# A change to a kernel

A Trainium2 kernel in Tile. Each change is traced through the code before it is run; then its result is given, and at the end why.

## The inputs

From the reference program:

~~~python
D_MODEL = 1024
BATCH = 1
SEQ = 256
DEPTH = 1
GRID_W = 64
CTX_LEN = 256
MIX_WIDTH = D_MODEL // 2
HEAD_DIM = 64
GQA_HEADS = MIX_WIDTH // HEAD_DIM
GQA_KV_HEADS = GQA_HEADS // 4
NA_HEADS = MIX_WIDTH // HEAD_DIM
NA_WIN_ROWS = 8
NA_WIN_COLS = 16
FOURIER_WIDTH = MIX_WIDTH
FOURIER_GROUPS = 4
FOURIER_GROUP_DIM = FOURIER_WIDTH // FOURIER_GROUPS
CONV_WIDTH = MIX_WIDTH
CONV_KERNEL = 31
N_BRANCHES = 4
N_EXPERTS = 16
N_EXPERT_GROUPS = 4
EXPERTS_PER_GROUP = N_EXPERTS // N_EXPERT_GROUPS
TOP_K = 2
EXPERT_FF = D_MODEL // 2
Q_BLOCK = 128
ROPE_THETA = 10000.0
EPS = 1e-6
ATTN_SCALE = HEAD_DIM ** -0.5
GQA_Q_WIDTH = GQA_HEADS * HEAD_DIM
GQA_KV_WIDTH = GQA_KV_HEADS * HEAD_DIM
NA_WIDTH = NA_HEADS * HEAD_DIM
PROJ_SIZES = (GQA_Q_WIDTH, GQA_KV_WIDTH, GQA_KV_WIDTH, NA_WIDTH, NA_WIDTH, NA_WIDTH,
              FOURIER_WIDTH, 2 * CONV_WIDTH, N_BRANCHES * D_MODEL)
PROJ_SPLITS = tuple(int(v) for v in np.cumsum(PROJ_SIZES)[:-1])
DEPTH_2 = 2
AAA_LORA = 64
def setup_inputs(seed=0):
    out = dict(first_inputs(seed))
    for name, value in second_inputs(seed + 1).items():
        if name != "x":
            out[name + "_2"] = value
    return out
def setup_inputs(seed=0):
    import zlib
    import numpy as np
    out = dict(_drawn_inputs(seed))
    spreads = {}
    factors = {'norm1_g': 4.086,
     'q_norm_g': 4.741,
     'k_norm_g': 8.0,
     'na_rpb': 8.0,
     'conv_b': 4.76,
     'conv_norm_g': 6.525,
     'ada_b_2': 3.993,
     'rw_w1_2': 8.0,
     'rw_w2_2': 8.0,
     'rw_a0_2': 5.172,
     'rw_a1_2': 5.127,
     'rw_a2_2': 4.966,
     'rw_kk_2': 8.0,
     'rw_ka_2': 8.0,
     'rw_gn_g_2': 7.905,
     'rw_gn_b_2': 6.078,
     'kv_ada_w_2': 7.07,
     'kv_ada_b_2': 8.0,
     'kv_knorm_2': 33.1,
     'fx_qnorm_2': 33.011,
     'moe_bgrp_2': 7.682,
     'moe_bexp_2': 5.97}
    for name, (base, spread) in spreads.items():
        noise = np.random.default_rng([zlib.crc32(name.encode()), seed]).standard_normal(out[name].shape)
        drawn = base * np.exp(spread * noise) if base else spread * noise
        out[name] = __import__('jax').numpy.asarray(drawn.astype(out[name].dtype))
    for name, factor in factors.items():
        out[name] = (out[name] * factor).astype(out[name].dtype)
    return out
~~~

## The kernel

This version passes the check below. Parts that the changes do not touch are left out, as marked.

~~~python
import itertools
import math
from contextlib import ExitStack, contextmanager
import numpy as np
import concourse.bass as bass
import concourse.tile as tile
from concourse import mybir
from concourse._compat import with_exitstack
FT = mybir.dt.float32
FR = mybir.dt.float32r
I32 = mybir.dt.int32
AF = mybir.ActivationFunctionType
OP = mybir.AluOpType
AX = mybir.AxisListType
ET = mybir.EngineType
NEG = -1.0e30
# ... lines 17 to 23 stand in the diff
BATCH2, STATIC2 = 32, 2
# ... lines 25 to 31 stand in the diff
def tile_keys():
    keys = [("mod", i) for i in range(12)] + [("win", i) for i in range(16)] + [("nab",)]
    keys += [("wb", n) for n in range(4)] + [("wo", i) for i in range(2)]
    keys += [("m1", e, i) for e in range(16) for i in range(3)]
    keys += [("ada", l, i) for l in range(2) for i in range(12)] + [("kva", i) for i in range(4)]
    keys += [("kr", i) for i in range(4)] + [("v", i) for i in range(4)]
    keys += [("lora1",), ("lora2",), ("lora3",)]
    keys += [("rwo", i) for i in range(2)] + [("kvw", i) for i in range(4)]
    keys += [("wqg", i) for i in range(4)] + [("fwo", i) for i in range(2)]
    keys += [("m2", l, e, i) for l in range(2) for e in range(32) for i in range(3)]
    return keys
KEYS = tile_keys()
INDEX = {k: i for i, k in enumerate(KEYS)}
def rows(w, k):
    n = w.shape[-1]
    return np.ascontiguousarray(w.reshape(k, 128, n).transpose(1, 0, 2)).reshape(128, k * n)
def gate_up(g, u, n):
    s = np.stack([g.reshape(4, 128, n, 512 // n), u.reshape(4, 128, n, 512 // n)], axis=3)
    return s.transpose(1, 0, 2, 3, 4).reshape(128, 4096)
def na_bias(rpb):
    t = np.arange(256)
    r, c = t // 64, t % 64
    st = np.clip(c - 8, 0, 48)
    dr = r[None, :] - r[:, None] + 7
    dc = c[None, :] - c[:, None] + 15
    ok = (c[None, :] >= st[:, None]) & (c[None, :] < st[:, None] + 16)
    b = rpb[:, dr, np.clip(dc, 0, 30)]
    b = np.where(ok[None], b, np.float32(NEG))
    return b.reshape(8, 2, 128, 256).transpose(2, 0, 1, 3).reshape(128, 4096)
def pack_tile(key, a):
    kind = key[0]
    s = slice(512 * key[-1], 512 * key[-1] + 512) if len(key) > 1 else None
    if kind == "mod":
        return rows(a["w_mod"][0][:, s], 8)
    if kind == "win":
        lo, hi = WIN_COLS[key[1]]
        return rows(a["w_in"][0][:, lo:hi], 8)
    if kind == "nab":
        return na_bias(a["na_rpb"][0])
    if kind == "wb":
        w = a["w_branch"][0, key[1]]
        if key[1] == 0:
            w = w.reshape(2, 4, 64, 1024).transpose(1, 0, 2, 3).reshape(512, 1024)
        return np.concatenate([rows(w[:, :512], 4), rows(w[:, 512:], 4)], axis=1)
    if kind == "wo":
        return rows(a["w_out"][0][:, s], 8)
    if kind == "m1":
# ... lines 79 to 87 left out
    if kind in ("kr", "v"):
        w, s = a["rw_rkv_2"][0], slice(256 * key[1], 256 * key[1] + 256)
        return rows(np.concatenate([w[1][:, s], w[0][:, s]], axis=1) if kind == "kr" else w[2][:, s], 8)
    if kind == "lora1":
        return rows(np.concatenate([a["rw_w1_2"][0], a["rw_a1_2"][0], a["rw_g1_2"][0]], axis=1), 8)
# ... lines 93 to 111 left out
    if kind == "m2":
# ... lines 113 to 115 left out
        r = slice(512 * i, 512 * i + 512)
        return gate_up(a["moe_wgate_2"][l, e][r], a["moe_wup_2"][l, e][r], 128 // BATCH2)
    raise KeyError(key)
def col(v):
    v = np.asarray(v)
    return v.reshape(-1, 128).T
# ... lines 122 to 130 left out
def pack_features(a):
    parts = []
    for k, w in PF_ITEMS:
        if k == "w_router":
            v = rows(a["w_router"], 8)
        elif k == "r2":
            v = np.concatenate([rows(np.concatenate([a["moe_wgrp_2"][l], a["moe_wexp_2"][l]], axis=1), 8)
                                for l in range(2)], axis=1)
        elif k in ("kn", "qn"):
            v = np.tile((a["kv_knorm_2"] if k == "kn" else a["fx_qnorm_2"][0]).reshape(64, 1), (2, 1))
        elif k == "ln":
            v = np.stack([a["ln_g_2"], a["ln_b_2"]], axis=2).reshape(64, 128).T
        elif k == "final":
            v = col(a["final_norm_g"])
        elif k == "kvf":
            v = rows(a["kv_w_2"][:, 2048:], 8)
        else:
            v = col(a[k])
        assert v.shape == (128, w), (k, v.shape)
        parts.append(v)
    return np.ascontiguousarray(np.concatenate(parts, axis=1))
PB_ITEMS = [("q_norm_g", 64), ("k_norm_g", 64), ("router_bias", 16), ("rb0", 36), ("rb1", 36),
            ("kv_fb_2", 16)]
PB_AT, _n = {}, 0
for _k, _w in PB_ITEMS:
    PB_AT[_k] = (_n, _n + _w)
    _n += _w
PB_N = _n
PR_ITEMS = ["final", "lng0", "lnb0", "lng1", "lnb1", "lng2", "lnb2",
            "lng3", "lnb3"]
def pack_rows(a):
    small = []
    for k, w in PB_ITEMS:
        if k in ("rb0", "rb1"):
            l = int(k[-1])
            v = np.concatenate([a["moe_bgrp_2"][l], a["moe_bexp_2"][l]])
        else:
            v = a[k].reshape(-1)
        assert v.shape == (w,), (k, v.shape)
        small.append(v)
    small = np.ascontiguousarray(np.concatenate(small)[None])
    rw = np.stack([a["rw_kk_2"][0], a["rw_ka_2"][0], a["rw_rk_2"][0].reshape(-1)])
    rw = np.ascontiguousarray(rw.reshape(3, 4, 256).transpose(1, 0, 2))
    big = [a["final_norm_g"]]
    for l in range(2):
        for i in range(2):
            big += [a["ln_g_2"][l, i], a["ln_b_2"][l, i]]
    return small, np.ascontiguousarray(np.stack(big)), rw
CS_AT = {}
def constants():
# ... lines 181 to 187 stand in the diff
        v = np.asarray(v, np.float64).reshape(128, -1).astype(np.float32)
# ... lines 189 to 207 stand in the diff
    add("fold", np.stack([q == 0, q == 1], axis=1))
    add("eps", np.broadcast_to(np.array([[1e-6, 1e-5, 64e-5, 1.0]]), (128, 4)))
    t = np.arange(256)
    inv = np.float32(10000.0) ** (-np.arange(16, dtype=np.float32) / np.float32(16))
    ang = np.concatenate([(t // 64).astype(np.float32)[:, None] * inv,
                          (t % 64).astype(np.float32)[:, None] * inv], axis=1)
    sp = lambda v: v.reshape(2, 128, 32).transpose(1, 0, 2)
    add("cos", sp(np.cos(ang)))
    add("sin", sp(np.sin(ang)))
    hs = (np.arange(32)[:, None] % 16) == np.arange(16)[None, :]
    add("onehot", np.concatenate([hs] * 4))
    cst = [np.ascontiguousarray(np.concatenate(v, axis=1)) for v in sets]
    w = 2 * np.pi * (np.outer(t, t) % 256) / 256
    f256 = np.concatenate([np.cos(w), np.sin(w)], axis=1)
    w = 2 * np.pi * (np.outer(p, p) % 128) / 128
    sc = 1.0 / math.sqrt(256 * 128)
    dft = np.concatenate([f256[:128], f256[128:], np.cos(w) * sc, -np.sin(w) * sc], axis=1)
    return *cst, np.ascontiguousarray(dft.astype(np.float32))
CST, CSR, DFT = constants()
class Kernel:
    def __init__(self, ctx, tc, io):
        self.tc, self.nc, self.io = tc, tc.nc, io
        nc = self.nc
        pool = lambda name, bufs, **k: ctx.enter_context(tc.tile_pool(name=name, bufs=bufs, **k))
        self.p1 = pool("keep", 1)
        self.pr = pool("ring", RING)
        self.pp = pool("psum", 8, space=bass.MemoryType.PSUM)
        ctx.enter_context(tc.manual_schedule())
        self.cst = self.p1.tile([128, CST.shape[1]], FT, name="cst")
        self.pf = self.p1.tile([128, PF_N], FT, name="pf")
        self.pb = self.p1.tile([128, PB_N], FT, name="pb")
        nc.scalar.dma_start(self.pf, io["pf"])
        nc.scalar.dma_start(self.cst, io["cst"])
        nc.gpsimd.dma_start(self.pb, io["pb"].to_broadcast([128, PB_N]))
        self.x = self.p1.tile([128, 2, 1024], FT, name="x")
        nc.scalar.dma_start(self.x, io["x"].rearrange("(t p) d -> p t d", p=128))
        self.ident = self.c("ident")
        self.rc = self.p1.tile([128, 16], FT, name="rc")
        self.par = 0
        self.xT = []
        self.pools, self.folds, self.line, self.raw, self.ready = {}, [], [], [], []
        self.later = []
        self.more, self.n_more, self.turn = None, 0, 0
    @contextmanager
    def work(self, phase):
        with ExitStack() as st:
            for size, n in zip(SIZES, POOLS[phase]):
                self.pools[size] = st.enter_context(self.tc.tile_pool(name=f"{phase}{size}", bufs=n))
            self.n_more = MORE.get(phase, 0)
            if self.n_more:
                self.more = st.enter_context(self.tc.tile_pool(name=f"{phase}ring", bufs=self.n_more))
# ... lines 259 to 264 left out
            self.more, self.n_more, self.turn = None, 0, 0
    def c(self, name):
        i, a, b = CS_AT[name]
        return (self.csr if i else self.cst)[:, a:b]
# ... lines 269 to 271 left out
    def b(self, name):
        a, b = PB_AT[name]
        return self.pb[:, a:b]
    def t(self, n, dt=FT):
        size = min(v for v in SIZES if v >= n)
        x = self.pools[size].tile([128, size], dt, name=f"w{size}", tag="w")
        return x[:, :n]
    def bank(self):
        return self.pp.tile([128, 512], FT, name="bank", tag="bank")
    def mm(self, out, lhsT, rhs, start=True, stop=True, **k):
        self.nc.tensor.matmul(out, lhsT, rhs, start=start, stop=stop, **k)
    def tr(self, out, x):
        self.nc.tensor.transpose(out, x, self.ident)
    def copy(self, out, x, eng=None):
        if eng is None:
            self.par ^= 1
            eng = "vs"[self.par]
        if eng == "v":
            self.nc.vector.tensor_copy(out, x)
        elif eng == "s":
            self.nc.scalar.activation(out, x, AF.Copy)
        else:
            self.nc.gpsimd.tensor_copy(out, x)
    def ring(self, half=False, dt=FT):
        if half or not self.more:
            pool = self.pr
        elif self.halves and (self.line or self.raw or self.ready):
            pool = self.more
        else:
            pool = self.pr if self.turn < RING else self.more
# ... lines 302 to 312 left out
    def parts(self, out, x, sub=None):
        self.copy(out[0], x, "s")
# ... lines 315 to 341 left out
    def dense3(self, key, h, width, out, side=None, nk=8):
# ... lines 343 to 354 left out
        for c, p in enumerate(banks):
            out(c, p)
    def affine(self, out, x, a, b, eng=None):
        if eng is None:
            self.par ^= 1
            eng = "vs"[self.par]
# ... lines 361 to 367 left out
    def prepare_mod(self, names, dst):
# ... lines 369 to 371 left out
        for i, n in enumerate(names):
            nc.scalar.activation(cs[:, :, i], self.f(n), AF.Silu)
        return cs
    def matvec(self, key, cs, outs):
# ... lines 376 to 387 left out
        self.copy(m, p, "s" if self.line else "v")
        def fold():
# ... lines 390 to 392 left out
            for v, (out, bias) in enumerate(outs):
# ... lines 394 to 408 left out
    def ada_tile(self, l, i):
        s = slice(48 * l + 4 * i, 48 * l + 4 * i + 4)
        self.matvec(("ada", l, i), self.cs2, [(self.ada[:, s], self.f("ada_b_2")[:, s])])
    def kva_tile(self, i):
        s = slice(4 * i, 4 * i + 4)
# ... lines 414 to 437 left out
    def spread(self, out, v, plus=0.0, by=1.0):
        for h in range(2):
            p = self.bank()
            for kk in range(4):
                self.mm(p[:, 128 * kk:128 * kk + 128],
                        v[:, 4 * h + kk:4 * h + kk + 1].to_broadcast([128, 128]), self.ident)
            if by == 1.0 and plus == 0.0:
                self.copy(out[:, 512 * h:512 * h + 512], p)
            else:
                self.nc.vector.tensor_scalar(out[:, 512 * h:512 * h + 512], p, plus, by, op0=OP.add, op1=OP.mult)
    def row(self, name, queue=None):
        x = self.t(1024)
        i = PR_ITEMS.index(name)
        (queue or self.nc.gpsimd).dma_start(x, self.io["pr"][i:i + 1].to_broadcast([128, 1024]))
        return x
    def transpose_to(self, out, x, tt, a=None, b=None):
        for h in range(2):
# ... lines 455 to 459 left out
            if a is None:
                self.copy(dst, p.rearrange("p (k n) -> p k n", k=4))
# ... lines 462 to 465 left out
    def features(self, x):
        y = [self.t(1024, FR), self.t(1024, FR)]
        for i, p in enumerate(self.transposed(x)):
# ... lines 469 to 515 left out
    def fold_router(self, w, n, A, B, out, plus=None):
        w = w.rearrange("p (k n) -> p k n", k=8)
        p = self.bank()
        for kk in range(8):
            self.mm(p[:, :n], B[:, kk:kk + 1].to_broadcast([128, 128]), w[:, kk, :], kk == 0, kk == 7)
# ... lines 521 to 524 left out
        self.nc.gpsimd.tensor_mul(w, w, A[:, :, None].to_broadcast([128, 8, n]))
# ... lines 526 to 533 left out
        for tt in range(2):
# ... lines 535 to 541 left out
    def dense(self, key, hT, width, out, tts=(0, 1), nk=8):
        t = self.w(*key).rearrange("p (k n) -> p k n", k=nk)
        for tt in tts:
# ... lines 545 to 549 left out
    def head_ss(self, p, n, out):
        sq = self.t(n * 64)
        self.nc.scalar.activation(sq, p, AF.Square)
        self.nc.vector.reduce_sum(out, sq.rearrange("p (h d) -> p h d", d=64), axis=AX.X)
    def rope_tables(self, g, scale):
# ... lines 555 to 561 left out
        ge = g2[:, None, :, 0].to_broadcast([128, 2, 32])
        go = g2[:, None, :, 1].to_broadcast([128, 2, 32])
# ... lines 564 to 573 left out
    def rope(self, x, r, tables, tt, n):
# ... lines 575 to 577 left out
        nc.vector.tensor_mul(xv, xv, r[:, :, None].to_broadcast([128, n, 64]))
# ... lines 579 to 582 left out
        nc.vector.tensor_mul(y4[:, :, :, 0], x4[:, :, :, 1], s4[:, None, :, 0].to_broadcast([128, n, 32]))
        nc.vector.tensor_mul(y4[:, :, :, 1], x4[:, :, :, 0], s4[:, None, :, 1].to_broadcast([128, n, 32]))
        nc.gpsimd.tensor_mul(xv, xv, gc[:, tt][:, None, :].to_broadcast([128, n, 64]))
        nc.vector.tensor_add(x, x, y)
    def attention_unit(self, qT, kT, j, v_at, yT, bias=None):
        nc = self.nc
        P = {}
        for tt in range(2):
            banks = [self.bank(), self.bank()]
            for a in range(2):
                s = slice(64 * a, 64 * a + 64)
                self.mm(banks[a], qT[s, j, 128 * tt:128 * tt + 128], kT(a, j))
            for a in range(2):
# ... lines 596 to 599 left out
                nc.vector.tensor_reduce(st[:, 0:1], p, axis=AX.X, op=OP.max, negate=True)
# ... lines 601 to 609 left out
        for a in range(2):
            PT[a] = self.t(1024).rearrange("p (c n) -> p c n", c=4)
            for tt in range(2):
# ... lines 613 to 616 left out
                self.copy(PT[a][:, :, 128 * tt:128 * tt + 128], p.rearrange("p (c n) -> p c n", c=4),
# ... lines 618 to 625 left out
    def mixer(self, x):
# ... lines 627 to 629 left out
        for tt in range(2):
# ... lines 631 to 655 left out
        for k, (m, o) in enumerate(((self.modx, 0), (self.modc, 8))):
# ... lines 657 to 668 left out
        def turned(k, out, scale=None):
# ... lines 670 to 673 left out
            if scale is None:
                self.copy(out, q)
            else:
                nc.scalar.activation(out, q, AF.Copy, scale=scale)
        def gkv(c, p):
            self.copy(kraw[:, c], p[:, :128], "v")
            self.copy(vg[:, c], p[:, 128:256], "s")
            self.head_ss(p[:, :128], 2, ss[:, 16 + 2 * c:18 + 2 * c])
        def to_nkT(c, p):
            k = self.t(512)
            self.copy(k, p)
            self.later.append(lambda: turned(k, nkT[:, :, 128 * c:128 * c + 128]))
        q = self.t(1024).rearrange("p (t n) -> p t n", t=2)
        def gq(tt, p):
            self.copy(q[:, tt], p, "v")
# ... lines 689 to 694 left out
        for tt in range(2):
            self.rope(q[:, tt], ss[:, 8 * tt:8 * tt + 8], tq, tt, 8)
        for c in range(4):
# ... lines 698 to 700 left out
            else:
                kv = kraw[:, c].rearrange("p (h d) -> p h d", d=64)
                nc.vector.tensor_mul(kv, kv, r[:, :, None].to_broadcast([128, 2, 64]))
                nc.gpsimd.tensor_mul(kv, kv, self.b("k_norm_g")[:, None, :].to_broadcast([128, 2, 64]))
        self.dense3(("win", 3), hT + cT, 512, to_nkT)
        self.dense3(("win", 4), hT + cT, 512, lambda c, p: self.copy(nv[:, c], p))
        cT.clear()
        gqT = four()
        for tt in range(2):
# ... lines 710 to 715 left out
            self.copy(gqT[:, :, 128 * tt:128 * tt + 128], p.rearrange("p (j n) -> p j n", j=4))
# ... lines 717 to 720 left out
        self.copy(gkT, p)
# ... lines 722 to 756 left out
        def fourier():
            y[2] = four(FR), four(FR)
            for g in range(4):
# ... lines 760 to 764 left out
                self.copy(m, p)
# ... lines 766 to 773 left out
        def taps():
            order = [15] + [t for t in range(31) if t != 15]
            for t in order:
                o = t - 15
                lo, hi = max(0, -o), min(256, 256 - o)
                for j in range(4):
                    if j < 3:
# ... lines 781 to 783 left out
                        else:
                            nc.vector.scalar_tensor_tensor(zc[:, j, lo:hi], zT[:, j, lo + o:hi + o],
                                                           cw[:, t, j:j + 1], zc[:, j, lo:hi],
# ... lines 787 to 790 left out
                    else:
                        m = self.t(256)
                        nc.gpsimd.tensor_scalar(m[:, lo:hi], zT[:, j, lo + o:hi + o], cw[:, t, j:j + 1],
                                                0.0, op0=OP.mult, op1=OP.add)
                        nc.gpsimd.tensor_add(zc[:, j, lo:hi], zc[:, j, lo:hi], m[:, lo:hi])
                yield
        def conv_end():
# ... lines 798 to 801 left out
            for j in range(4):
                self.mm(p[:, :256], self.c("ones"), sq[:, j, :], j == 0, j == 3)
# ... lines 804 to 806 left out
            nc.vector.tensor_mul(zc, zc, r[:, None, :].to_broadcast([128, 4, 256]))
# ... lines 808 to 825 left out
        self.dense3(("win", 6), hT, 512, lambda tt, p: self.copy(za[:, tt], p), side)
# ... lines 827 to 835 left out
        self.dense3(("win", 5), hT, 512, lambda tt, p: self.copy(u[:, tt], p), side)
        at["u"] = u
        nqT = four()
        def to_nqT(tt, p):
            k = self.t(512)
            self.copy(k, p)
# ... lines 842 to 845 left out
        def branch(n, first, last):
            for i in range(2):
                s = slice(512 * i, 512 * i + 512)
# ... lines 849 to 860 left out
                for tt, p in enumerate(banks):
# ... lines 862 to 864 left out
                for tt, p in enumerate(banks):
# ... lines 866 to 882 left out
        for i in range(2):
            def out(tt, p, i=i):
                s = slice(512 * i, 512 * i + 512)
# ... lines 886 to 892 left out
    def first_max(self, v, n, iota):
# ... lines 894 to 896 left out
        bc = lambda x: x[:, :, None].to_broadcast([128, 2, n])
        nc.vector.reduce_max(m, v, axis=AX.X)
        nc.vector.tensor_tensor(eq, v, bc(m), op=OP.is_equal)
        nc.vector.tensor_mul(eq, eq, iota[:, None, :n].to_broadcast([128, 2, n]))
        nc.vector.reduce_max(k, eq, axis=AX.X)
        nc.vector.tensor_tensor(eq, eq, bc(k), op=OP.is_equal)
        return eq, m
    def router(self, w, n):
        p = self.bank()
        w = w.rearrange("p (k n) -> p k n", k=8)
        for tt, banks in enumerate(self.xT):
            xT = [self.t(512), self.t(512)]
            for v, q, e in zip(xT, banks, "vs"):
                self.copy(v, q, e)
# ... lines 911 to 915 left out
    def zeroed(self):
        zero = self.t(512, FR)
        self.nc.gpsimd.tensor_scalar(zero, self.cst[:, :512], 0.0, None, op0=OP.mult)
# ... lines 919 to 922 left out
    def experts(self, E, key, src, A, B, M, gates, batch, static, acc, extra, end=lambda: None):
# ... lines 924 to 926 left out
        self.mm(p[:, :2 * E], self.c("utS"), M.rearrange("p t n -> p (t n)"), True, False, skip_group_check=True)
        self.mm(p[:, E:2 * E], self.c("ones"), M[:, 0], False, True, skip_group_check=True)
# ... lines 929 to 933 left out
        def one_hot(lo, hi):
            for tt in range(2):
                nc.vector.tensor_tensor(oh[:, tt, lo:hi], iota.to_broadcast([128, hi - lo, batch]),
                                        pos[:, tt, lo:hi][:, :, None].to_broadcast([128, hi - lo, batch]),
                                        op=OP.is_equal)
        def gather(onehot, n, out):
            for k2 in range(0, 8, 2):
# ... lines 941 to 945 left out
                for i in range(2):
                    self.affine(out[:, k2 + i, :], p[:, n * i:n * i + n], A[:, k2 + i:k2 + i + 1],
                                B[:, k2 + i:k2 + i + 1], "vs"[k2 // 2 % 2])
                yield
        def feed(x, ws, side=lambda: None):
# ... lines 951 to 965 left out
            self.copy(hT, p[:, :w // 2], "v")
# ... lines 967 to 976 left out
        def gather_out(y, p):
            w = 1024 // nt
            for q in range(nt):
                self.copy(y[:, w * q:w * q + w], p[batch * q:batch * q + batch, :w], "vs"[q % 2])
# ... lines 981 to 986 left out
        def later(b, ps_, gt_, ws):
# ... lines 988 to 990 left out
            bc = lambda v: v[:, :, None].to_broadcast([128, 2, batch])
            nc.vector.tensor_scalar(d, ps_, -float(batch) * b, None, op0=OP.add)
            nc.vector.tensor_tensor(o, iota.to_broadcast([128, 2, batch]), bc(d), op=OP.is_equal)
# ... lines 994 to 1001 left out
            self.copy(gT[:batch], p[:batch, :256], "s")
# ... lines 1003 to 1007 left out
        def take(lo, n):
            x = self.t(8 * batch * n).rearrange("p (k n) -> p k n", k=8)
            for j in range(n):
                xg[lo + j] = x[:, :, batch * j:batch * j + batch]
            yield from gather(lambda tt: oh[:, tt, lo:lo + n, :], batch * n, x)
        gTs = {}
        def weigh(lo):
            g = self.pools[256].tile([128, 2, nt, batch], FT, name="gates", tag="gates", bufs=2)
            for tt in range(2):
                nc.gpsimd.tensor_mul(g[:, tt], oh[:, tt, lo:lo + nt, :],
                                     gate[:, tt, lo:lo + nt][:, :, None].to_broadcast([128, nt, batch]))
# ... lines 1019 to 1022 left out
            gTs[lo] = self.t(256)
            self.copy(gTs[lo], p[:, :256], "s")
            yield
        def add(lo, y):
            yield from combine(gTs.pop(lo), y)
# ... lines 1028 to 1037 left out
        for tt in range(2):
            self.mm(p[:, :E], self.c("ones"), M[:, tt], tt == 0, tt == 1)
# ... lines 1040 to 1043 left out
        nc.vector.reduce_max(nb[:1, E:E + 1], nb[:1, :E], axis=AX.X)
# ... lines 1045 to 1049 left out
        for e in range(E):
# ... lines 1051 to 1060 left out
            r = slice(batch * (e % nt), batch * (e % nt) + batch)
# ... lines 1062 to 1078 left out
    def overflow(self, E, key, cnt, pos, gate, static, most, later):
# ... lines 1080 to 1084 left out
        with tc.If(n > static):
            nc.vector.memset(ec, 1.0)
            with tc.For_i(0, E, 1) as e:
# ... lines 1088 to 1096 left out
                for src, dst in ((pos, pe), (gate, ge)):
                    nc.vector.tensor_mul(m, src, sel[:, None, :].to_broadcast([128, 2, E]))
                    nc.vector.reduce_sum(dst, m, axis=AX.X)
# ... lines 1100 to 1102 left out
    def moe1(self, x):
# ... lines 1104 to 1106 left out
        for tt in range(2):
# ... lines 1108 to 1113 left out
        for tt in range(2):
            nc.vector.scalar_tensor_tensor(sc[:, tt], p[:, tt], r[:, tt:tt + 1], self.rc, op0=OP.mult, op1=OP.add)
        nc.scalar.activation(sc, sc, AF.Sigmoid)
        for tt in range(2):
            nc.scalar.activation(xn[:, tt], x[:, tt], AF.Copy, scale=r[:, tt:tt + 1])
        nc.vector.tensor_add(sel, sc, self.b("router_bias")[:, None, :].to_broadcast([128, 2, 16]))
# ... lines 1120 to 1125 left out
        nc.vector.reduce_max(gs.rearrange("p t g -> p (t g)"), pairs, axis=AX.X)
        g, _ = self.first_max(gs, 4, self.c("down"))
        nc.vector.tensor_scalar(g, g, -NEG, NEG, op0=OP.mult, op1=OP.add)
        nc.vector.tensor_add(s4, s4, g.rearrange("p t g -> p (t g)")[:, :, None].to_broadcast([128, 8, 4]))
# ... lines 1130 to 1134 left out
        def gates():
            nc.vector.tensor_mul(gate, M, sc)
            nc.vector.reduce_sum(ss, gate, axis=AX.X)
            nc.vector.reciprocal(ss, ss)
            nc.vector.tensor_mul(gate, gate, ss[:, :, None].to_broadcast([128, 2, 16]))
# ... lines 1140 to 1148 left out
        for tt in range(2):
            for h in range(2):
                s = slice(512 * h, 512 * h + 512)
# ... lines 1152 to 1159 left out
    def moe2(self, l, x):
# ... lines 1161 to 1165 left out
        bc = lambda v, n: v[:, :, None].to_broadcast([128, 2, n])
        lg = v3(36)
        nc.vector.tensor_add(lg, p, self.b(f"rb{l}")[:, None, :].to_broadcast([128, 2, 36]))
# ... lines 1169 to 1172 left out
        nc.vector.tensor_add(el3, el3, g[:, :, :, None].to_broadcast([128, 2, 4, 8]))
# ... lines 1174 to 1179 left out
        def gates():
# ... lines 1181 to 1186 left out
            nc.vector.reduce_sum(pg, ex, axis=AX.X)
            nc.vector.reciprocal(pg, pg)
            nc.vector.reduce_sum(z, e8, axis=AX.X)
# ... lines 1190 to 1193 left out
            nc.vector.reduce_sum(ss, gate, axis=AX.X)
# ... lines 1195 to 1212 left out
        for tt in range(2):
            st = self.stats()
            for h in range(2):
                s = slice(512 * h, 512 * h + 512)
# ... lines 1217 to 1232 left out
    def rwkv(self, x):
# ... lines 1234 to 1236 left out
        for tt, banks in enumerate(self.xT):
            for kk in range(8):
                self.affine(hT[:, kk, 128 * tt:128 * tt + 128], banks[kk // 4][:, 128 * (kk % 4):128 * (kk % 4) + 128],
                            ada[:, 8 + kk:9 + kk], ada[:, kk:kk + 1], "vs"[kk // 4])
# ... lines 1241 to 1260 left out
        def lora(i, lo, n):
            m = mix(i)
            p = self.bank()
            for kk in range(8):
                self.mm(p[:n, :256], l1[:, kk, lo:lo + n], m[:, kk, :], kk == 0, kk == 7)
# ... lines 1266 to 1270 left out
        self.copy(al[:64], p, "s")
# ... lines 1272 to 1275 left out
        p = self.bank()
        for kk in range(8):
            self.mm(p[96:, :256], l1[:, kk, 256:288], m[:, kk, :], kk == 0, kk == 7)
        nc.scalar.activation(gl[96:, 256:], p[96:, :256], AF.Sigmoid)
        xk, xr = mix(2), mix(0)
        xv = mix(3, xx)
        yT = self.t(2048).rearrange("p (k n) -> p k n", k=8)
        todo, new = [], []
        def project():
            for q in range(4):
                k, r, v = (self.t(512).rearrange("p (t n) -> p t n", t=2) for _ in range(3))
                par = self.pools[256].tile([128, 3, 256], FT, name="rw", tag="rw", bufs=2)
                nc.gpsimd.dma_start(par, self.io["pq"][q:q + 1].to_broadcast([128, 3, 256]))
                nc.gpsimd.tensor_scalar(par[:, 1], par[:, 1], 0.5, 0.0, op0=OP.mult, op1=OP.add)
                kr = self.w("kr", q).rearrange("p (k n) -> p k n", k=8)
                wv = self.w("v", q).rearrange("p (k n) -> p k n", k=8)
                for i in range(2):
                    n = slice(128 * i, 128 * i + 128)
                    new.append(self.wkv(2 * q + i, k[:, :, n], r[:, :, n], v[:, :, n], par[:, :, n],
                                        wl, al, gl, l2, l3, yT))
                for dst, src, t in ((k, xk, kr[:, :, :256]), (r, xr, kr[:, :, 256:]), (v, xv, wv)):
                    for tt in range(2):
                        p = self.bank()
                        for kk in range(8):
                            self.mm(p[:, :256], src[:, kk, 128 * tt:128 * tt + 128], t[:, kk, :], kk == 0, kk == 7)
                            if kk == 3:
                                yield
                        self.copy(dst[:, tt], p[:, :256], "s")
                        if dst is v and tt == 1:
                            todo.extend(new)
                            new.clear()
                        yield
        proj, live, tick, last = project(), [], 0, -99
        state = dict(more=True, n=0)
        def dense():
            state["n"] += 1
            if state["n"] % FILL == 0 or not state["more"]:
                self.filler(36)
            elif len(todo) < 2:
                state["more"] = next(proj, "end") != "end"
        while not todo:
            dense()
        while state["more"] or todo or live:
            if todo and len(live) < LIVE and tick >= last + EVERY:
                live.append(todo.pop(0))
                last = tick
# ... lines 1322 to 1328 stand in the diff
            tick += 1
        for _ in back:
            pass
        self.need(36)
        self.fold_moe2(0)
        gt = self.t(1024)
        self.spread(gt, ada[:, 16:24], plus=1.0)
        self.sublayer_out("rwo", yT, gt, x, self.dense)
        return x
    def sublayer_out(self, key, yT, gt, x, dense):
        nc = self.nc
        st = [self.stats(), self.stats()]
        for i in range(2):
            def out(tt, p, i=i):
                s = slice(512 * i, 512 * i + 512)
                y = self.t(512)
                nc.vector.tensor_mul(y, p, gt[:, s])
                nc.vector.scalar_tensor_tensor(x[:, tt, s], x[:, tt, s], ALPHA, y, op0=OP.mult, op1=OP.add)
                nc.vector.bn_stats(st[tt][:, i], x[:, tt, s])
                if i == 1:
                    self.normalise(x[:, tt], st[tt])
            dense((key, i), yT, 512, out)
    def wkv(self, pair, k, r, v, par, wl, al, gl, l2, l3, yT):
        nc = self.nc
        cs = slice(128 * pair, 128 * pair + 128)
        v2 = lambda x: x.rearrange("p t n -> p (t n)")
        hd = lambda x: x.rearrange("p t (h d) -> p t h d", d=64)
        h2 = lambda x: x.rearrange("p (t h) -> p t h", t=2)
        bh = lambda x: h2(x)[:, :, :, None].to_broadcast([128, 2, 2, 64])
        br = lambda i: par[:, i:i + 1, :].to_broadcast([128, 2, 128])
        def tok():
            return self.t(256).rearrange("p (t n) -> p t n", t=2)
        sw, a = tok(), tok()
        p = self.bank()
        for i, x in enumerate((wl, al)):
            for tt in range(2):
                o = 256 * i + 128 * tt
                self.mm(p[:, o:o + 128], x[:65, 128 * tt:128 * tt + 128], l2[:65, i, cs])
        nc.scalar.activation(v2(sw), p[:, :256], AF.Tanh, scale=0.5)
        nc.scalar.activation(v2(a), p[:, 256:], AF.Tanh, scale=0.5)
        yield
        P, Pi, Pp = tok(), tok(), tok()
        p, pC = self.bank(), self.bank()
        self.mm(p[:, :256], self.c("cumI"), v2(sw))
        self.mm(p[:, 256:], self.c("cumE"), v2(sw))
        for tt in range(2):
            self.mm(pC[:, 0:1], sw[:, tt], self.c("cross")[:, tt:tt + 1], tt == 0, tt == 1)
        PC = self.t(1)
        bias = self.c("cumb")
        nc.scalar.activation(v2(P), p[:, :256], AF.Exp, bias=bias[:, 0:1])
        nc.scalar.activation(v2(Pi), p[:, :256], AF.Exp, bias=bias[:, 1:2], scale=-1.0)
        nc.scalar.activation(v2(Pp), p[:, 256:], AF.Exp, bias=bias[:, 2:3])
        nc.scalar.activation(PC, pC[:, 0:1], AF.Exp, bias=bias[:, 3:4])
        yield
        kk, t = tok(), sw
        nc.vector.tensor_mul(kk, k, br(0))
        nc.scalar.activation(v2(t), v2(kk), AF.Square)
        nrm = self.t(4)
        nc.vector.reduce_sum(h2(nrm), hd(t), axis=AX.X)
        nc.vector.scalar_tensor_tensor(t, a, -1.0, br(1), op0=OP.add, op1=OP.mult)
        nc.vector.scalar_tensor_tensor(k, t, 1.0, k, op0=OP.add, op1=OP.mult)
        nc.vector.tensor_scalar(nrm, nrm, 1e-24, -2.0, op0=OP.max, op1=OP.mult)
        nc.vector.reciprocal(nrm, nrm)
        nc.vector.tensor_mul(hd(Pp), hd(Pp), bh(nrm))
        nc.vector.scalar_tensor_tensor(a, a, 1.0, kk, op0=OP.add, op1=OP.mult)
        yield
        nc.vector.tensor_mul(Pp, Pp, kk)
        nc.vector.tensor_mul(a, a, Pi)
        nc.vector.tensor_mul(P, P, r)
        nc.vector.tensor_mul(Pi, Pi, k)
        Ah, Bh, Rh, Kh = Pp, a, P, Pi
        bonus = self.t(4)
        nc.gpsimd.tensor_mul(t, r, k)
        nc.gpsimd.tensor_mul(t, t, br(2))
        nc.vector.reduce_sum(h2(bonus), hd(t), axis=AX.X)
        yield
        AR, BK = (self.t(512).rearrange("p (w n) -> p w n", w=2) for _ in range(2))
        for s0, s1, dst, e in ((Bh, Kh, BK, "s"), (Ah, Rh, AR, "v")):
            p = self.bank()
            for i, src in enumerate((s0, s1)):
                for tt in range(2):
                    o = 256 * i + 128 * tt
# ... lines 1411 to 1465 stand in the diff
                self.mm(p[o + 32:o + 64, 32 * g:32 * g + 32], N[o:o + 32, g, o + 32:o + 64], T[o:o + 32, g, :])
        for o, e in ((32, "v"), (96, "s")):
            self.copy(X[o:o + 32], p[o:o + 32, :128].rearrange("p (g n) -> p g n", n=32), e)
        yield
        p = self.bank()
        for g in range(4):
# ... lines 1472 to 1484 stand in the diff
        for tt in range(2):
            p = self.bank()
            if S is not None:
                self.mm(p[:, :128], AR[:, 0, tts[tt]], S, True, False, skip_group_check=True)
            for i, h in heads:
                self.mm(p[:, h], Lak[:, 2 * i + tt, :], v[:, tt, h], S is None, True, skip_group_check=True)
            z, U = self.t(128), self.t(128)
            self.copy(z, p[:, :128], "s")
# ... lines 1493 to 1499 stand in the diff
            for i, h in heads:
                self.mm(p[hi, h], N[lo, 2 * i + tt, hi], U[lo, h])
            nc.vector.tensor_add(z[hi], z[hi], p[hi, :128])
# ... lines 1503 to 1509 stand in the diff
                p = self.bank()
                for i, h in heads:
                    self.mm(p[h, :64], Bh[:, 0, h], U[:, h], True, False)
                    self.mm(p[h, :64], Kh[:, 0, h], v[:, 0, h], False, True)
                S1 = self.t(128)
                nc.gpsimd.memset(S1, 0.0)
                for i, h in heads:
                    nc.vector.tensor_scalar(S1[h, h], p[h, :64], PC[h], None, op0=OP.mult)
            p = self.bank()
            if S is not None:
                self.mm(p[:, :128], AR[:, 1, tts[tt]], S, True, False, skip_group_check=True)
            for i, h in heads:
                self.mm(p[:, h], Mrk[:, 2 * i + tt, :], v[:, tt, h], S is None, False, skip_group_check=True)
                self.mm(p[:, h], Mrb[:, 2 * i + tt, :], U[:, h], False, True, skip_group_check=True)
            self.copy(y[:, tt], p[:, :128], "s")
            if tt == 0:
                S = S1
            yield
        mean = self.t(4)
        nc.vector.reduce_sum(h2(mean), hd(y), axis=AX.X)
        nc.vector.tensor_scalar(mean, mean, 1.0 / 64, None, op0=OP.mult)
        nc.vector.tensor_sub(hd(y), hd(y), bh(mean))
        yield
        sq = a
        nc.scalar.activation(v2(sq), v2(y), AF.Square)
        var = self.t(4)
        nc.vector.reduce_sum(h2(var), hd(sq), axis=AX.X)
        self.rsqrt(var, 64, 2)
        nc.gpsimd.tensor_mul(hd(v), hd(v), bh(bonus))
        nc.vector.tensor_mul(hd(y), hd(y), bh(var))
        yield
        p, pg = self.bank(), self.bank()
        for tt in range(2):
            self.tr(p[:, 128 * tt:128 * tt + 128], y[:, tt])
            self.tr(p[:, 256 + 128 * tt:384 + 128 * tt], v[:, tt])
        self.mm(pg[:, :256], l3[:, cs], gl[:, :256], True, False)
        self.mm(pg[:, :256], l2[96:, 0, cs], gl[96:, 256:], False, True)
        out = yT[:, pair, :]
        self.affine(out, p[:, :256], self.f("rw_gn_g_2")[:, pair:pair + 1], self.f("rw_gn_b_2")[:, pair:pair + 1], "s")
        nc.vector.tensor_add(out, out, p[:, 256:])
        nc.vector.tensor_mul(out, out, pg[:, :256])
    def fox(self, x):
        nc = self.nc
        self.stream(*[("kvw", 0), ("kvw", 1), ("wqg", 0), ("wqg", 1), ("wqg", 2), ("kvw", 2), ("wqg", 3), ("kvw", 3),
                      ("fwo", 0), ("fwo", 1)])
        self.ahead()
# ... lines 1556 to 1565 left out
        for tt in range(2):
# ... lines 1567 to 1569 left out
        nc.vector.tensor_add(z, p[:, :32].rearrange("p (t n) -> p t n", t=2),
                             self.b("kv_fb_2")[:, None, :].to_broadcast([128, 2, 16]))
# ... lines 1572 to 1577 left out
        def sums():
            p = self.bank()
            self.mm(p[:, :16], self.c("utI"), l[:, 0])
            self.mm(p[:, 16:32], self.c("ones"), l[:, 0], True, False)
            self.mm(p[:, 16:32], self.c("utI"), l[:, 1], False, True)
# ... lines 1583 to 1594 left out
        def sums_T():
            for y in ys:
# ... lines 1597 to 1600 left out
                self.copy(y, p[:, :256], "s")
# ... lines 1602 to 1604 left out
        def heads_T(dst, i, scale, eighth):
            def out(tt, p):
# ... lines 1607 to 1610 left out
                nc.vector.tensor_mul(y.rearrange("p (h d) -> p h d", d=64), p.rearrange("p (h d) -> p h d", d=64),
                                     ss[:, :, None].to_broadcast([128, 8, 64]))
# ... lines 1613 to 1629 left out
        def unit(j):
            e, st = {}, {}
            for a in range(2):
                h, f = slice(64 * a, 64 * a + 64), slice(64 * a, 64 * a + 32)
# ... lines 1634 to 1643 left out
                nc.vector.tensor_add(d, d, self.c("causal")[:, None, :].to_broadcast([128, 2, 128]))
                e[a], st[a] = self.t(384), self.t(4)
                for tt in range(2):
                    o = slice(128 * tt, 128 + 256 * tt)
                    nc.vector.tensor_reduce(st[a][:, tt:tt + 1], p[:, o], axis=AX.X, op=OP.max, negate=True)
# ... lines 1649 to 1652 left out
            for a in range(2):
# ... lines 1654 to 1657 left out
                self.copy(pT[a], p[:, :384], "s")
# ... lines 1659 to 1661 left out
            for a in range(2):
                s = slice(128 * j + 64 * a, 128 * j + 64 * a + 64)
# ... lines 1664 to 1668 left out
            for a in range(2):
                s = slice(128 * j + 64 * a, 128 * j + 64 * a + 64)
# ... lines 1671 to 1686 left out
        for i in range(2):
            self.dense3(("wqg", 2 + i), hq, 512, gates(i), side)
            self.dense3(("kvw", 2 + i), hk, 512,
                        lambda tt, p: self.copy(v[:, tt, 512 * i:512 * i + 512], p), side)
# ... lines 1691 to 1708 left out
PHASES = ["mixer", "moe1", "rwkv", "moe2a", "fox", "moe2b"]
# ... lines 1710 to 1712 left out
def arrays_of(a, keys=KEYS):
# ... lines 1714 to 1718 left out
    pb, pr, pq = pack_rows(a)
    return {"x": np.ascontiguousarray(a["x"][0]), "ctx": np.ascontiguousarray(a["ctx"][0]), "w": w,
            "pf": pack_features(a), "pb": pb, "pr": pr, "pq": pq, "cst": CST, "csr": CSR, "dft": DFT}
# ... lines 1722 to 1733 left out
~~~

## The check

Each version is built for the chip and then run in the instruction-level simulator with its race detector on. The run must end, and the outputs must be finite and agree with the reference within bounds. A version can fail by a data race, a semaphore race, a deadlock, NaN or inf, wrong values, a read of memory that it has not written, or a refusal by the build. The simulator fills memory that was never written with NaN and refuses most reads of bytes that still belong to an earlier tile. Tile gives a tile its slot at its first write; tiles of one tag take their slots in the order in which the code first writes them, while other ready work may be reordered; a deadlock over slots is found when the kernel is built.

## Change 1, to the kernel above

~~~diff
--- before.py
+++ after.py
@@ -17,7 +17,7 @@
 EM5 = math.exp(-0.5)
 ALPHA = 4 ** 0.25
 RING = 3
-LIVE, EVERY, PROJ, FILL = 3, 8, 3, 4
+LIVE, EVERY, PROJ, FILL, TAIL = 3, 8, 3, 8, 6
 FILL_1 = 14
 SIDE_TAPS, LATE = 2, 1
 BATCH1, STATIC1 = 64, 2
@@ -25,7 +25,7 @@
 MORE = {"mixer": 1, "moe1": 3, "moe2a": 3, "moe2b": 3}
 HALVES = {"mixer": 2, "fox": 2}
 SIZES = (64, 128, 256, 512, 1024, 2048)
-POOLS = {"mixer": (9, 4, 5, 7, 13, 3), "moe1": (12, 4, 9, 4, 8, 4), "rwkv": (8, 11, 14, 24, 4, 6),
+POOLS = {"mixer": (9, 4, 5, 7, 13, 3), "moe1": (12, 4, 9, 4, 8, 4), "rwkv": (7, 19, 14, 14, 8, 6),
          "moe2a": (12, 4, 8, 3, 11, 3), "fox": (12, 4, 10, 18, 9, 4), "moe2b": (12, 4, 8, 3, 11, 3)}
 WIN_COLS = [(0, 512), (512, 768), (768, 1280), (1280, 1792), (1792, 2304), (2304, 2816),
             (2816, 3328), (3328, 3840)] + [(3840 + 512 * i, 4352 + 512 * i) for i in range(8)]
@@ -181,7 +181,6 @@
     p = np.arange(128)
     q = p % 32
     n32 = np.arange(32)
-    blk = lambda n: (p[:, None] // n) == (p[None, :] // n)
     sets = [[], []]
     def add(name, v, which=0):
         n = sum(x.shape[1] for x in sets[which])
@@ -189,19 +188,20 @@
         CS_AT[name] = (which, n, n + v.shape[1])
         sets[which].append(v)
     add("ident", np.eye(128))
+    add("ones", np.ones((128, 128)))
     add("utS", p[:, None] < p[None, :])
-    add("ones", np.ones((128, 128)))
     add("utI", p[:, None] <= p[None, :])
     cum = [(p[:, None] <= p[None, :]) * 1.0 - (p[:, None] < 64), (p[:, None] < p[None, :]) * 1.0 - (p[:, None] < 64)]
     add("cumI", -EM5 / 2 * cum[0], 1)
     add("cumE", -EM5 / 2 * cum[1], 1)
     add("cross", -EM5 / 2 * np.stack([p >= 64, p < 64], axis=1), 1)
     add("cumb", -EM5 / 2 * np.stack([cum[0].sum(0), -cum[0].sum(0), cum[1].sum(0), np.full(128, 128)], axis=1), 1)
-    add("d4", (p[:, None] < p[None, :]) & blk(4), 1)
+    blk = lambda n: (q[:, None] // n) == (n32[None, :] // n)
+    add("d4", (q[:, None] < n32[None, :]) & blk(4), 1)
     for n in (4, 8, 16):
-        add(f"off{n}", (p[:, None] < p[None, :]) & blk(2 * n) & ~blk(n), 1)
+        add(f"off{n}", (q[:, None] < n32[None, :]) & blk(2 * n) & ~blk(n), 1)
     add("i32", q[:, None] == n32[None, :], 1)
-    add("bd", (p[:, None] // 32) == np.arange(4)[None, :], 1)
+    add("bd", (p[:, None] // 32) % 2 == np.arange(2)[None, :], 1)
     add("iota", np.broadcast_to(1 + np.arange(64)[None, :], (128, 64)))
     add("down", np.broadcast_to(64 - n32[None, :], (128, 32)))
     add("causal", np.where(p[:, None] >= p[None, :], 0.0, NEG))
@@ -1322,7 +1322,7 @@
             for i, g in enumerate(list(live)):
                 if next(g, "end") == "end":
                     live.remove(g)
-                if (tick + i) % PROJ == 0:
+                if (tick + i) % (PROJ if state["more"] else TAIL) == 0:
                     dense()
             if not live:
                 dense()
@@ -1411,55 +1411,54 @@
                     self.tr(p[:, o:o + 128], src[:, tt])
             self.copy(dst, p.rearrange("p (w n) -> p w n", w=2), e)
         yield
-        full = lambda: self.t(512).rearrange("p (g n) -> p g n", n=128)
         mat = lambda: self.t(128).rearrange("p (g n) -> p g n", n=32)
         rep = lambda name, n: self.c(name)[:, None, :].to_broadcast([128, n, self.c(name).shape[1]])
         f2 = lambda x: x.rearrange("p g n -> p (g n)")
         heads = [(i, slice(64 * i, 64 * i + 64)) for i in range(2)]
         tts = [slice(128 * tt, 128 * tt + 128) for tt in range(2)]
-        def products(w, x, mask):
-            out = full()
-            pb = [self.bank(), self.bank()]
-            for tt in range(2):
-                for i, h in heads:
-                    self.mm(pb[i][:, 128 * tt:128 * tt + 128], BK[h, w, tts[tt]], AR[h, x, tts[tt]])
+        def products(w):
+            out = self.t(1024).rearrange("p (i t x n) -> p i t x n", i=2, t=2, x=2)
             for i, h in heads:
-                nc.vector.tensor_mul(out[:, 2 * i:2 * i + 2], pb[i][:, :256].rearrange("p (t n) -> p t n", t=2),
-                                     rep(mask, 2))
-            return out
-        N = products(0, 0, "utS")
-        off = [full(), full()]
-        nc.gpsimd.tensor_mul(off[1], N, rep("off4", 4))
+                p = self.bank().rearrange("p (t x n) -> p t x n", t=2, x=2)
+                for tt in range(2):
+                    self.mm(p[:, tt], BK[h, w, tts[tt]], AR[h, :, tts[tt]])
+                nc.vector.tensor_mul(out[:, i], p, ut[:, None].to_broadcast([128, 2, 2, 128]))
+            return [out[:, :, :, x].rearrange("p i t n -> p (i t) n") for x in range(2)]
+        a0 = CS_AT["utS"][1]
+        ut = self.cst[:, a0:a0 + 256].rearrange("p (x n) -> p x n", x=2)
+        N, Mrb = products(0)
+        blocks = [slice(32 * c, 32 * c + 32) for c in range(4)]
+        Nc, off, D = mat(), mat(), mat()
+        for c, o in enumerate(blocks):
+            self.copy(Nc[o], N[o, :, o], "vs"[c % 2])
         yield
-        nc.vector.tensor_mul(off[0], N, rep("d4", 4))
-        Dc, D = mat(), mat()
-        nc.vector.reduce_sum(Dc, off[0].rearrange("p g (c n) -> p g n c", n=32), axis=AX.X)
-        nc.vector.transpose(f2(D), f2(Dc))
+        nc.vector.tensor_mul(off, Nc, rep("d4", 4))
+        nc.vector.transpose(f2(D), f2(off))
         yield
         def times(L, Rr):
             p = self.bank()
             for g in range(4):
-                self.mm(p[:, 32 * g:32 * g + 32], L[:, g, :], Rr[:, g, :])
+                for o in blocks:
+                    self.mm(p[o, 32 * g:32 * g + 32], L[o, g, :], Rr[o, g, :])
             return p[:, :128]
-        F = Dc
-        nc.vector.tensor_add(f2(F), times(off[0], D), f2(D))
-        nc.vector.tensor_add(D, D, rep("i32", 4))
+        F = mat()
+        nc.vector.tensor_add(f2(F), times(off, D), f2(D))
+        nc.gpsimd.tensor_add(D, D, rep("i32", 4))
         yield
-        T, TT, L = mat(), mat(), full()
-        nc.vector.tensor_add(f2(T), times(off[0], F), f2(D))
+        T, TT, L = mat(), mat(), self.t(256).rearrange("p (g n) -> p g n", n=64)
+        nc.vector.tensor_add(f2(T), times(off, F), f2(D))
         X = D
-        for j, n in enumerate((4, 8, 16, 32)):
+        for n in (4, 8, 16):
+            nc.gpsimd.tensor_mul(off, Nc, rep(f"off{n}", 4))
             nc.vector.transpose(f2(TT), f2(T))
-            nc.vector.tensor_mul(L.rearrange("p g (c n) -> p g c n", n=32),
-                                 TT[:, :, None, :].to_broadcast([128, 4, 4, 32]),
-                                 self.c("bd")[:, None, :, None].to_broadcast([128, 4, 4, 32]))
-            if n < 16:
-                nc.gpsimd.tensor_mul(off[j % 2], N, rep(f"off{2 * n}", 4))
-            if n < 32:
-                self.copy(f2(X), times(off[(j + 1) % 2], T), "s")
-                yield
-                nc.vector.tensor_add(f2(T), times(L, X), f2(T))
-                yield
+            yield
+            self.copy(f2(X), times(off, T), "s")
+            yield
+            nc.vector.tensor_add(f2(T), times(TT, X), f2(T))
+            yield
+        nc.vector.transpose(f2(TT), f2(T))
+        nc.vector.tensor_mul(L.rearrange("p g (c n) -> p g c n", n=32), TT[:, :, None, :].to_broadcast([128, 4, 2, 32]),
+                             self.c("bd")[:, None, :, None].to_broadcast([128, 4, 2, 32]))
         p = self.bank()
         for g in range(4):
             for o in (0, 64):
@@ -1472,13 +1471,9 @@
             for o in (0, 64):
                 self.mm(p[o:o + 32, 32 * g:32 * g + 32], X[o + 32:o + 64, g, :], TT[o + 32:o + 64, g, :])
         for o, e in ((0, "v"), (64, "s")):
-            self.copy(L[o:o + 32, :, o + 32:o + 64], p[o:o + 32, :128].rearrange("p (g n) -> p g n", n=32), e)
+            self.copy(L[o:o + 32, :, 32:], p[o:o + 32, :128].rearrange("p (g n) -> p g n", n=32), e)
         yield
-        Lak = products(1, 0, "utS")
-        yield
-        Mrb = products(0, 1, "utI")
-        yield
-        Mrk = products(1, 1, "utI")
+        Lak, Mrk = products(1)
         yield
         lo, hi = slice(0, 64), slice(64, 128)
         y, S = tok(), None
@@ -1493,7 +1488,7 @@
             yield
             p = self.bank()
             for i, h in heads:
-                self.mm(p[lo, h], L[lo, 2 * i + tt, lo], z[lo, h])
+                self.mm(p[lo, h], L[lo, 2 * i + tt, :], z[lo, h])
             self.copy(U[lo], p[lo, :128], "v")
             yield
             p = self.bank()
@@ -1503,7 +1498,7 @@
             yield
             p = self.bank()
             for i, h in heads:
-                self.mm(p[hi, h], L[hi, 2 * i + tt, hi], z[hi, h])
+                self.mm(p[hi, h], L[hi, 2 * i + tt, :], z[hi, h])
             self.copy(U[hi], p[hi, :128], "v")
             yield
             if tt == 0:
~~~

### Trace

1. The hunks in order.
   - Constants line: `FILL` goes from 4 to 8, and `TAIL` = 6 is new.
   - `POOLS["rwkv"]`: tag `w` slots change to 64: 8→7, 128: 11→19, 512: 24→14, 1024: 4→8. Sizes 256 and 2048 keep 14 and 6.
   - `constants()`: `ones` moves ahead of `utS`. `d4` and `off4/8/16` become 32 columns wide, and `bd` becomes 2 wide.
   - `rwkv`: the modulus becomes `PROJ if state["more"] else TAIL`.
   - `wkv`: `products(w)` makes two masked matrices in one 1024 tile. `Nc`, `off` and `D` are compact 32-column blocks, `times` uses 32×32 matmuls, and `L` is 64 wide.
   - `L[lo, 2 * i + tt, :]` and `L[hi, 2 * i + tt, :]` replace `L[lo, 2 * i + tt, lo]` and `L[hi, 2 * i + tt, hi]`.

2. Constants. In set 0, `ident` is at 0, `ones` at 128, `utS` at 256 and `utI` at 384. `a0 = CS_AT["utS"][1]` gives 256, so `self.cst[:, 256:512]` viewed as `(x n)` has x=0 = utS and x=1 = utI. `blk` is now defined before `add("d4", ...)` and after `q` and `n32`. `(q[:, None] < n32[None, :]) & blk(4)` has shape 128×32. `zeroed` reads `self.cst[:, :512]`, which is still only 0/1 values. Any left-out line that slices `cst` by number cannot be judged. Closed on the printed lines.

3. `products(w)`. For i=0, `h` = 0:64. The bank is viewed [128,2,2,128], which is 512 fp32, one bank. `self.mm(p[:, tt], BK[h, w, tts[tt]], AR[h, :, tts[tt]])` has lhsT [64,128], rhs [64,2,128] and out [128,2,128], 256 columns. Does the tt=1 start flag damage tt=0? The Trainium skill's PSUM page states that `first_mm` clears bits, not data, and nothing accumulates later, so tt=0 stands. Heads 0 and 1 use different row groups but separate banks. All 512 columns are written before the multiply reads them.

4. Is the pairing right? From `(Bh, Kh, BK, "s"), (Ah, Rh, AR, "v")`, w=0 is B, w=1 is K, x=0 is A and x=1 is R. The old calls were (0,0,utS), (1,0,utS), (0,1,utI) and (1,1,utI). `N, Mrb = products(0)` and `Lak, Mrk = products(1)` give exactly these. The result view has i stride 512 and t stride 256, so `(i t)` merges with step 256 and count 4; index 2i+tt is at 512i+256tt. The multiply has one PSUM input and one SBUF input, with a mask of free shape 2×2×128. Legal.

5. `Nc`. `self.copy(Nc[o], N[o, :, o], "vs"[c % 2])` runs for c=0..3 on partitions 0, 32, 64 and 96, [32,4,32] each. All 128 partitions are filled, by two engines on disjoint quadrants, and Tile orders the reader behind both. `off = Nc*d4` equals the old diagonal blocks, because the old mask was zero outside them. `transpose(f2(D), f2(off))` works on 32×32 blocks, giving the same D as the old reduction plus transpose.

6. `times`. For g=0 and c=3: `self.mm(p[96:128, 0:32], L[96:128, 0, :], Rr[96:128, 0, :])`, K=32, M=32, N=32, tile (96,96). Sixteen matmuls fill p[:, :128], so the following read sees no unwritten byte.

7. Do row tiles collide in this bank? The PSUM page of the Trainium skill quotes AWS that different row tiles may not access one bank at the same time. It measures the TensorE collision per bank × quadrant, and finds accesses to different quadrants of one bank clean for engine pairs. Here row tile c writes only quadrant c, so two row tiles never meet in one quadrant; within a quadrant the row tile is constant over g. The unchanged lines `self.mm(p[o:o + 32, ...], X[o + 32:o + 64, ...])` also write one bank from row tiles 32 and 96, in quadrants 0 and 2. The AWS wording stays as a small residual risk. Each region is its own start/stop group, so a bit cleared in a quadrant loses nothing.

8. The doubling by hand. F = off^T·D + D, then D += i32 on GpSimd (SBUF operands only), then T = off^T·F + D, as before. `X = D` is first written after T has read D.
   - n=4: `off = Nc*off4`, X = off^T·T, T += TT^T·X. The old trip used `off[1]` = N·off4.
   - n=8: off8; the old trip used `off[0]`, refilled with off8 in its first trip.
   - n=16: off16; the old trip used `off[1]`, refilled in its second trip.
   
   The single `off` is rewritten by GpSimd after the PE read of it, an order that Tile tracks. The old `L` was block-diagonal TT, so `times(TT, X)` by blocks is equal.

9. `L`. t(256) as [128,4,64]; `bd` = ((p//32)%2 == c). Partition 40 puts TT in columns 32:64, and partition 70 in columns 0:32. The multiply writes all 256 columns. Then `L[o:o + 32, :, 32:]` for o=0 and o=64 receives the coupling, the former `o + 32:o + 64`. `L[hi, 2 * i + tt, :]` is [64,64] with K on 64:128 and output p[hi], which matches the old columns 64:128. Values agree.

10. Space. Old rwkv columns: 512+1408+3584+12288+4096+12288 = 34176. New: 448+2432+3584+7168+8192+12288 = 34112. That is 256 bytes less per partition, and `CSR` shrinks from 810 to 424 columns. No overflow by this change.

11. Do slots run out? One `wkv` has about 35 steps. Starts come at ticks 0, 8, 16 and then about 35, so ages are x, x+8, x+16, or x, x+19, x+27.
    - 1024: N/Mrb live from age 7 to about 32, Lak/Mrk from 21. Ages 13, 21, 29 give 1+2+2 = 5 of 8, leaving 3 for left-out tiles.
    - 512: AR and BK live from 6 to 21, then AR alone. Three units need at most 5. k, r, v need up to 7 (one v, two full sets). That is 12 of 14, or 13 if `gl` sits there.
    - 128: Nc, off, D, T, TT are about 5 each in ages 11–18; later z, U, S are 2–3. The peak is near 13 of 19.
    - 64: PC, bonus and a statistic give about 6 of 7.

12. Size 256 keeps 14 while `L` is new. At ages 4, 23, 31: sw, a, P, Pi, Pp, kk = 6; a, Pi, L = 3; a, L, y = 3. Total 12. `L` takes its slot only at its first write, around age 19. If `wl` and `al` are 256 tiles, 14 is met exactly; their allocations are left out. No printed line shows a shortage.

13. Loop control. With `state["more"]` false, `dense()` calls only `self.filler(36)`. Fewer calls leave more for `self.need(36)` after the loop. `while state["more"] or todo or live` still drains: `project` advances on seven calls of eight, and `if not live: dense()` remains. The bodies of `filler` and the stream order are left out. No generator holds a bank across a yield in the changed lines.

14. Weighing. Products, masks, compact blocks and L indices all agree with the old arithmetic, and every new operand is written before it is read. The riskiest new access is the four row tiles in one bank in `times`, closed by `p[o, ...]` matching `L[o, ...]`, one quadrant per row tile. The remaining doubt is the tight 64 and 256 slot counts, which would show as a deadlock at the build. The forecast is a pass.

Verdict before the run: it passes the check (chance of passing: 77 in 100).

### Result

The version passed the check.

## Why change 1 passed

A near version was refused by the build:

~~~text
ValueError: Not enough space for pool "rwkv2048" with 48 kb per partition, max_allocated=0 in MemoryType.SB. There was 47.625 kb per partition left
  Pool allocated at kernel.py:255
  line 1726, in kernel: tile_kernel(tc, io)
~~~

From that version to this one:

~~~diff
--- before.py
+++ after.py
@@ -18,5 +18,5 @@
 ALPHA = 4 ** 0.25
 RING = 3
-LIVE, EVERY, PROJ, FILL = 3, 8, 3, 4
+LIVE, EVERY, PROJ, FILL, TAIL = 3, 8, 3, 8, 6
 FILL_1 = 14
 SIDE_TAPS, LATE = 2, 1
@@ -26,5 +26,5 @@
 HALVES = {"mixer": 2, "fox": 2}
 SIZES = (64, 128, 256, 512, 1024, 2048)
-POOLS = {"mixer": (9, 4, 5, 7, 13, 3), "moe1": (12, 4, 9, 4, 8, 4), "rwkv": (8, 22, 17, 12, 8, 6),
+POOLS = {"mixer": (9, 4, 5, 7, 13, 3), "moe1": (12, 4, 9, 4, 8, 4), "rwkv": (7, 19, 14, 14, 8, 6),
          "moe2a": (12, 4, 8, 3, 11, 3), "fox": (12, 4, 10, 18, 9, 4), "moe2b": (12, 4, 8, 3, 11, 3)}
 WIN_COLS = [(0, 512), (512, 768), (768, 1280), (1280, 1792), (1792, 2304), (2304, 2816),
@@ -1323,5 +1323,5 @@
                 if next(g, "end") == "end":
                     live.remove(g)
-                if (tick + i) % PROJ == 0:
+                if (tick + i) % (PROJ if state["more"] else TAIL) == 0:
                     dense()
             if not live:
~~~

The build could most easily have refused the pools for space; the line that keeps it right is `"rwkv": (7, 19, 14, 14, 8, 6)`. For tag `w` it asks 64·7 + 128·19 + 256·14 + 512·14 + 1024·8 + 2048·6 = 34112 columns of 4 bytes, 133.25 KiB per partition. The kernel before the change asked 34176 columns, 133.5 KiB.

The near version's `(8, 22, 17, 12, 8, 6)` asks 34304 columns, 134 KiB. Its message gives 48 KiB needed for `rwkv2048` (six slots of 8 KiB) and 47.625 left, a lack of 384 bytes. The only differing line that changes these pools saves 192 columns, 768 bytes, all in pools opened before that one, so it now fits with 384 bytes spare. The deciding rule, that a pool must fit whole in the bytes left, comes from the message.

The 512 slots given up are affordable because the code holds fewer 512 tiles: N with Mrb and Lak with Mrk each share one 1024 tile, `off` goes from two 512 tiles to one 128 tile, and `L` from a 512 tile to a 256 tile. No printed change explains the one 64 slot given up; the build settles it. The arithmetic of `times` holds because every 32×32 product there stays in its own block, `self.mm(p[o, 32 * g:32 * g + 32], L[o, g, :], Rr[o, g, :])`.

The trace in hindsight. Step 10 decided it: 256 bytes fewer in the pools than in the version that passed. The smaller `CSR` is no saving outside these pools: with the limit in the message, the earlier kernel could not have fitted if its 810 columns lay beside its 34176.

Step 11 is false in "about 35 steps", "Starts come at ticks 0, 8, 16" and "x+19, x+27": the printed `wkv` has 32 yields, so 33 `next` calls. The third unit waits for the twelfth advance of `project` on q = 1, which comes at tick 23, and starts at tick 24. The fourth starts at tick 33 and the fifth at 41, so the two older units are ahead by 16 and 24, then 9 and 25, then 8 and 17. The ages used in steps 11 and 12 therefore do not occur together, but counted over the real ones the peaks stay 5 and, in step 12, 12.

Step 13 is false in "`project` advances on seven calls of eight": `elif len(todo) < 2` also stops it while two units wait.

Steps 11 and 12 guessed at left-out holders of 64, 256, 512 and 1024 slots; the build settles that these counts suffice. Step 7's doubt about row tiles sharing a bank is not run on a chip.

To carry over. When a change trades slots between size classes of a pool set, multiply out columns times slots times bytes for both versions, and check that tiles made smaller or merged in the same change justify each count lowered.
